# A change to a kernel

A Trainium2 kernel in raw Bass. Each change is traced through the code before it is run; then its result is given, and at the end why.

## The inputs

From the reference program:

~~~python
D_MODEL = 1024
BATCH = 1
SEQ = 512
DEPTH = 1
HEAD_DIM = 64
MIX_WIDTH = D_MODEL
ATTN_WIDTH = MIX_WIDTH // 2
ATTN_Q_HEADS = ATTN_WIDTH // HEAD_DIM
ATTN_KV_HEADS = 2
KV_WIDTH = ATTN_KV_HEADS * HEAD_DIM
WINDOW = 128
ATTN_BLOCK = 128
RWKV_WIDTH = MIX_WIDTH // 4
RWKV_HEADS = RWKV_WIDTH // HEAD_DIM
DECAY_LORA = 64
ICLR_LORA = 64
RWKV_LN_EPS = 64e-5
GLA_VAL_WIDTH = MIX_WIDTH // 4
GLA_HEADS = 4
GLA_VAL_DIM = GLA_VAL_WIDTH // GLA_HEADS
GLA_KEY_WIDTH = GLA_VAL_WIDTH // 2
GLA_KEY_DIM = GLA_KEY_WIDTH // GLA_HEADS
GLA_GATE_LORA = 16
GLA_GATE_NORMALIZER = 16.0
GLA_CHUNK = 64
IN_SPLITS = (ATTN_WIDTH, KV_WIDTH, KV_WIDTH, ATTN_WIDTH,
             3 * RWKV_WIDTH, RWKV_WIDTH,
             GLA_KEY_WIDTH, GLA_KEY_WIDTH, GLA_VAL_WIDTH, GLA_VAL_WIDTH)
IN_WIDTH = 2 * ATTN_WIDTH + 2 * KV_WIDTH + 4 * RWKV_WIDTH + 2 * GLA_KEY_WIDTH + 2 * GLA_VAL_WIDTH
NORM_EPS = 1e-6
DEPTH_2 = 2
N_META = 16
BLOCK_Q = 128
ROPE_THETA = 10000.0
RMS_EPS = 1e-6
def setup_inputs(seed=0):
    out = dict(first_inputs(seed))
    for name, value in second_inputs(seed + 1).items():
        if name != "x":
            out[name + "_2"] = value
    return out
def setup_inputs(seed=0):
    import zlib
    import numpy as np
    out = dict(_drawn_inputs(seed))
    spreads = {}
    factors = {'attn_sinks': 4.357,
     'rwkv_mu_w': 8.0,
     'rwkv_a0': 4.001,
     'rwkv_k_k': 5.165,
     'rwkv_k_a': 2.887,
     'rwkv_ln_w': 3.394,
     'rwkv_ln_b': 4.687,
     'gla_gk_b': 3.448,
     'gla_norm_w': 3.373,
     'da_lambda_q1_2': 8.0,
     'da_subln_2': 3.265,
     'dsa_norm_2': 4.327,
     'dsa_idx_k_norm_2': 5.623,
     'ffn_norm_2': 2.877,
     'ffn_conv_b_2': 2.923}
    for name, (base, spread) in spreads.items():
        noise = np.random.default_rng([zlib.crc32(name.encode()), seed]).standard_normal(out[name].shape)
        drawn = base * np.exp(spread * noise) if base else spread * noise
        out[name] = __import__('jax').numpy.asarray(drawn.astype(out[name].dtype))
    for name, factor in factors.items():
        out[name] = (out[name] * factor).astype(out[name].dtype)
    return out
~~~

## The kernel

This version passes the check below. Parts that the changes do not touch are left out, as marked.

~~~python
import math
from contextlib import ExitStack
import numpy as np
from concourse import mybir
P = 128
D = 1024
KT = D // P
T1 = 512
META = 16
T2 = T1 + META
HALF = T2 // 2
FFN = 2816
FT = FFN // P
RING = 8
# ... lines 15 to 18 left out
COLUMNS = [
# ... lines 20 to 30 left out
N_ADA = 16
N_GATE = 8
# ... lines 33 to 49 left out
def build(nc, ins, out_t):
# ... lines 51 to 57 left out
    def sb(name, shape, dt=F32):
        return ctx.enter_context(nc.sbuf_tensor(name, shape, dt))
    def sem(name):
        return ctx.enter_context(nc.semaphore(name))
    class Steps:
        def __init__(self, eng, counter):
            self.eng, self.counter, self.n = eng, counter, 0
        def did(self, ins):
            ins.then_inc(self.counter, 1)
            self.n += 1
            return ins
        def settle(self):
            self.eng.wait_ge(self.counter, self.n)
        def link(self, ins):
            self.did(ins)
            self.settle()
    psum = ctx.enter_context(nc.psum_tensor("banks", [P, 8, 512], F32))
# ... lines 75 to 77 left out
    ones = sb("ones", [P, P])
    identb = sb("identb", [P, P], BF16)
    causalb = sb("causalb", [P, P], BF16)
    rs = sb("rs", [P, T2])
    ada = sb("ada", [P, 24])
    small = sb("small", [P, 64])
# ... lines 84 to 93 left out
    ring = first.enter_context(nc.sbuf_tensor("ring", [P, RING, KT * P], F32))
    hn_raw = first.enter_context(nc.sbuf_tensor("hn_raw", [P, KT * (T2 + 1)], F32))
    hn1 = hn_raw[:, 0:KT * T2].rearrange("p (k t) -> p k t", k=KT)
    h1 = hn_raw[:, 0:KT * (T1 + 1)].rearrange("p (k t) -> p k t", k=KT)
# ... lines 98 to 110 left out
    def col(name, i=0, n=1):
        a = COL[name][0] + i
        return cols[:, a:a + n]
    c1 = Carve(arena, ARENA)
    bones = c1.take(P)
    agate = c1.take(4, T1)
    rgate = c1.take(2, T1)
# ... lines 118 to 124 stand in the diff
    front = c1.at
    gq = c1.take(T1)
    gk = c1.take(T1)
    gv = c1.take(2, T1)
# ... lines 129 to 131 left out
    att_at = c1.at
# ... lines 133 to 143 left out
    cond = c1.take(D)
    gate_w = c1.take(D)
# ... lines 146 to 215 left out
    wch = vch[:, 0, :]
# ... lines 217 to 222 left out
    cb.at = ARENA2 - 8 * 2 * T2 - 5 * 1024
# ... lines 224 to 236 left out
    heads_out.enter_context(nc.sbuf_tensor("ahead_of_o_lo", [P, 2 * T2], F32))
    o_lo = heads_out.enter_context(nc.sbuf_tensor("o_lo", [P, KT, T2], F32R))
    heads_out.enter_context(nc.sbuf_tensor("ahead_of_o_hi", [P, ARENA2 - 8 * 2 * T2 - 10 * T2], F32))
# ... lines 240 to 242 left out
    third.enter_context(nc.sbuf_tensor("tables_again", [P, 2 * T2], F32))
# ... lines 244 to 248 left out
    def rope_t(i, j):
        return rope_buf[:, i % 2, j, :]
    def prob(u, c):
        return prob_buf[:, u % 4, c, :]
    def prob1(j):
# ... lines 254 to 261 stand in the diff
                   r_prod r_masked r_tokps r_toksb
        r_n0 r_nready r_tps r_tsb r_xps x_upd r_wps r_wsb r_wtsb r_mps r_msb r_ups r_usb r_kps r_sps r_ssb r_dps r_dsb r_yps r_ysb
                r_done x1_done
# ... lines 265 to 271 stand in the diff
    def bank(b, n=T1):
        return psum[:, b, 0:n]
    def pair(g, parts=P):
        return psum[0:parts, 2 * (g % 3):2 * (g % 3) + 2, 0:HALF]
    def halves(v):
        return v.rearrange("p (a b) -> p a b", a=2)
# ... lines 278 to 303 left out
    EPS = 1e-6
# ... lines 305 to 321 left out
    def out_bank(n, c=0, width=P):
        at = n % 4 * P + c * width
# ... lines 324 to 338 left out
        earlier = n - S_DA + 1
# ... lines 340 to 346 left out
    def tensor_block2(pe):
        mm = nc.tensor.matmul
# ... lines 349 to 359 left out
        def norm_sum(v):
# ... lines 361 to 364 left out
        def project(s0, groups, v, free, after=None):
# ... lines 366 to 502 left out
        def residual(s0, base, first_free):
            for g in range(KT):
# ... lines 505 to 515 left out
                last.then_inc(S["slot_used"], 1)
        def residual_read(g, base):
            pe.wait_ge(S["res_done"], base + (7, 8, 6)[g])
        def ffn(i, v, s_up, s_down, base):
# ... lines 520 to 526 left out
            for g in range(KT):
# ... lines 528 to 531 left out
                for part in range(3):
# ... lines 533 to 537 left out
                    last.then_inc(S["slot_used"], 1)
                    n += 1
        pe.wait_ge(S["lam_prod"], 1)
        mm(psum[:, 0, 0:2], ones[:, :], stat2[:, 0:2], start=True, stop=True).then_inc(S["lam_sum"], 1)
# ... lines 542 to 563 left out
        def dsa_free(g):
            if g < 3:
                residual_read(g, 8)
                return
            g -= 3
# ... lines 569 to 596 stand in the diff
                pe.wait_ge(S["i_relu"], i - 2)
            q = qiz[:, hd // 2, hd % 2, n * P:n * P + w]
            if n < 4:
                last = mm(psum[:, 2 * (i % 3), 0:keys(n)], q, ki2[:, 0:keys(n)], start=True, stop=True)
            else:
                for a in range(2):
                    last = mm(psum[0:16, 2 * (i % 3) + a, 0:HALF], q, ki2[:, a * HALF:(a + 1) * HALF], start=True, stop=True)
            last.then_inc(S["i_sc"], 1)
        pe.wait_ge(S["i_relu"], 32)
# ... lines 606 to 622 left out
    def pool_block2(pool):
# ... lines 624 to 632 left out
        pool.wait_ge(S["norm_var"], 5)
# ... lines 634 to 638 left out
    def weight_high(act, n):
        if n >= N_SLOTS:
            return
        act.wait_ge(S["slot_used"], max(S_DA, n - SPLIT + 1))
        j = n - S_DA
        act.wait_ge(raw_loaded[j % RAW], 16 * (j // RAW + 1))
        nc.scalar.activation(w_hi[:, j % SPLIT, :], raw[:, j % RAW, :], ACT.Copy).then_inc(S["w_hi_done"], 1)
    def act_block2(act):
        A = nc.scalar.activation
        st = Steps(act, S["act_step"])
        st.n = 1
# ... lines 650 to 670 left out
        def scatter(i, p, dst):
            act.wait_ge(S["rope_done"], i + 1)
            for r in range(4):
                m = 4 * p + r
                for half, src in enumerate((rope_t(i, 0), rope_t(i, 3))):
                    at = 64 * (m % 2) + 32 * half
# ... lines 677 to 692 left out
        def da_attention():
            def exps(u):
# ... lines 695 to 698 left out
                for c in range(2):
                    A(sc_sb(prob(u, c), n), sc_bank(n, c), ACT.Exp, bias=stat[0:w, u % 4, c:c + 1], scale=-1.0,
                      accum_out=esum[0:w, 2 * u + c:2 * u + c + 1]).then_inc(S["a_exp"], 1)
# ... lines 702 to 754 left out
        def ffn(i, v, s_up):
            def product_high(m):
                act.wait_ge(S["prod_done"], FT * i + m + 1)
                A(a_hi[:, m, :], u_c[:, (2 * m + 1) % 4, :], ACT.Copy).then_inc(S["a_hi_done"], 1)
            for g in range(N_UP):
# ... lines 760 to 762 left out
                if g % 2:
                    act.wait_ge(S["conv_done"], N_UP * i + g)
                    A(u_c[:, (g - 1) % 4, :], u_c[:, (g - 1) % 4, :], ACT.Silu).then_inc(S["silu_done"], 1)
# ... lines 766 to 768 left out
        act.wait_ge(S["meta_in"], 16)
# ... lines 770 to 790 left out
        act.dma_start(cosT, ins["cosT"]).then_inc(S["rope_in"], 16)
        act.dma_start(sinT, ins["sinT"]).then_inc(S["rope_in"], 16)
        ffn(0, 3, S_UP0)
        residual(4, S_DOWN0, 3, 8, lambda k: col("dsa_norm", k))
# ... lines 795 to 799 left out
            act.wait_ge(S["zeroed"], 2)
            scatter(i, i - 8, lambda m: qiz[:, m // 2, m % 2, :])
        ahead(S_DSA + 4)
# ... lines 803 to 812 stand in the diff
                act.wait_ge(S["i_acc"], i - 1)
            A(sc_sb(prob1(i % 2), n), idx_bank(i, n), ACT.Relu, scale=0.125).then_inc(S["i_relu"], 1)
        act.wait_ge(S["zeroed"], 3)
# ... lines 816 to 828 left out
    def vector_block2(ve, st):
        V = nc.vector
# ... lines 831 to 836 left out
        def norm_tile(v, k, gain):
            if v < 6:
                ve.wait_ge(S["x_hi"], KT * (v - 2) + k + 1)
                V.scalar_tensor_tensor(out=hn_lo[:, k, :], in0=h[:, k, :], scalar=gain(k), in1=hn_hi[:, k, :].bitcast(F32),
                                       op0=ALU.mult, op1=ALU.subtract).then_inc(S["hn_ready"], 1)
            if k:
                ve.wait_ge(S["norm_sq"], KT * v + k + 1)
# ... lines 844 to 846 left out
        def norm_scale(v, between=None):
            ve.wait_ge(S["norm_sum"], v + 1)
            V.tensor_scalar(halves(rs[:, :]), psum[:, 6:8, 0:HALF], 1.0 / D, EPS, ALU.mult, ALU.add).then_inc(S["norm_var"], 1)
            if between is not None:
                weight_low(between)
            ve.wait_ge(S["norm_std"], v + 1)
# ... lines 853 to 859 left out
        rs2 = halves(rs[:, :])
        cos2, sin2 = halves(cosT), halves(sinT)
        def rope(i, s0, g, lows=True):
            if lows and g:
                weight_low(s0 + g + 2)
            ve.wait_ge(S["slot_used"], s0 + g + 2)
# ... lines 866 to 900 left out
        def da_attention():
# ... lines 902 to 936 left out
            def scale(hd):
# ... lines 938 to 1035 left out
        ve.wait_ge(S["norm_sum"], 2)
        V.tensor_scalar(rs[:, 0:T1], bank(1), 1.0 / D, 1e-6, ALU.mult, ALU.add).then_inc(S["norm_var"], 1)
        weight_low(S_DA)
        weight_low(S_DA + 1)
        ve.wait_ge(S["norm_std"], 2)
        st.link(V.reciprocal(rs[:, 0:T1], rs[:, 0:T1]))
        scaled = st.n
        for g in range(KT + 2):
            if g < KT:
                st.did(V.scalar_tensor_tensor(out=y1(g), in0=y1(g), scalar=small[:, 16 + g:17 + g], in1=rs[:, 0:T1], op0=ALU.mult, op1=ALU.mult))
            if 0 < g <= KT:
                ve.wait_ge(S["dve_step"], scaled + g)
                V.tensor_tensor(h[:, g - 1, META:T2], h[:, g - 1, META:T2], y1(g - 1), ALU.add).then_inc(S["x1_done"], 1)
# ... lines 1049 to 1064 left out
        residual(3, S_DAO, 1, 0, lambda k: col("ffn_norm", k))
        ffn(0, 3, S_UP0, S_DOWN0, 8, lambda k: col("dsa_norm", k))
        norm_scale(4, S_DSA + 2)
        ve.wait_ge(S["rope_in"], 64)
        scale_tables()
        weight_low(S_DSA + 3)
        for i in range(2):
# ... lines 1072 to 1092 stand in the diff
            own, other = (ka, kb) if q % 2 == 0 else (kb, ka)
            st.did(V.tensor_tensor(rope_t(0, 0)[r], own[r], cosT[r], ALU.mult))
            st.did(V.tensor_tensor(rope_t(0, 1)[r], other[r], sinT[r], ALU.mult))
        st.settle()
# ... lines 1097 to 1104 stand in the diff
        for i, (n, hd) in enumerate([(n, hd) for n in range(1, 5) for hd in range(8)]):
            w = TILES[n][1]
            ve.wait_ge(S["i_relu"], i + 1)
            s = sel[0:w, n - 1, 0:keys(n)]
            r = prob1(i % 2)[0:w, 0:keys(n)]
            if hd == 0:
                V.tensor_scalar(s, r, wtok[0:w, n - 1, 0:1], None, ALU.mult).then_inc(S["i_acc"], 1)
            else:
                V.scalar_tensor_tensor(out=s, in0=r, scalar=wtok[0:w, n - 1, hd:hd + 1], in1=s, op0=ALU.mult, op1=ALU.add).then_inc(S["i_acc"], 1)
            ve.wait_ge(S["i_acc"], i + 1)
# ... lines 1115 to 1131 left out
        residual(5, S_DSAO, 1, 16, lambda k: col("ffn_norm", 8 + k))
        ffn(1, 5, S_UP1, S_DOWN1, 24)
        norm_scale(6)
        for k in range(KT):
# ... lines 1136 to 1148 stand in the diff
        for n in range(RING, S_IN1 + 2):
            refill(n)
        sp.dma_start(loraW, ins["lora1"]).then_inc(S["lora_in"], 16)
# ... lines 1152 to 1157 stand in the diff
            refill(n)
        sp.dma_start(h[:, :, 0:META], ins["metaT"]).then_inc(S["meta_in"], 16)
        for dst, name in ((bones, "bones"), (causalf[:, :], "causalf"), (rmask[:, :], "rmask"),
                          (lvlmask[:, :, :], "lvlmask"), (glamask[:, :, :], "glamask"), (diagmask[:, :], "diagmask"), (gblock[:, :], "gblock"),
                          (reset64[:, :], "reset64"), (reset128[:, :], "reset128")):
            sp.dma_start(dst, ins[name]).then_inc(S["consts_in"], 16)
        for n in range(S_IN1 + 10, S_DA):
            refill(n)
            j = n - S_IN1 - 20
            if 0 <= j < N_GATE:
                if j:
                    sp.wait_ge(S["gate_used"], j)
                sp.dma_start(gate_w, ins["gate_w"][j]).then_inc(S["gate_in"], 16)
        sp.wait_ge(S["slot_used"], S_OUT1 + 1)
        for r in range(RAW):
            sp.dma_start(raw[:, r, :], ins["weights"][S_DA + r]).then_inc(raw_loaded[r], 16)
        for j in range(RAW, N_SLOTS - S_DA):
            sp.wait_ge(*split_of(S_DA + j - RAW))
            sp.dma_start(raw[:, j % RAW, :], ins["weights"][S_DA + j]).then_inc(raw_loaded[j % RAW], 16)
        for k in range(0, KT, 2):
            sp.wait_ge(S["final_done"], k + 2)
            sp.dma_start(out_t[:, k:k + 2, :], h[:, k:k + 2, META:T2]).then_inc(S["out_stored"], 16)
        sp.wait_ge(S["out_stored"], 16 * (KT // 2))
    @block.tensor
    def _(pe):
        mm = nc.tensor.matmul
        def slot(n):
            pe.wait_ge(w_loaded[n % RING], 16 * (n // RING + 1))
            return ring[:, n % RING, :].rearrange("p (k m) -> p k m", k=KT)
        def norm_sums1(v):
            for k in range(KT):
                pe.wait_ge(S["norm_sq"], KT * v + k + 1)
                last = mm(bank(1), ones[:, :], hn1[:, k, 0:T1], start=k == 0, stop=k == KT - 1)
# ... lines 1191 to 1196 stand in the diff
            elif n > ALONE:
                pe.wait_ge(S["in1_evac"], n - 1)
            elif n >= 8:
                pe.wait_ge(S["in1_evac"], n - 7)
        def in1(item, g, rhs=lambda k: h1[:, k, 1:T1 + 1], between=None):
            w = slot(S_IN1 + g)
            free_bank(item)
            for k in range(KT):
                if g == 0:
                    pe.wait_ge(S["hn_ready"], k + 1)
                last = mm(in_bank(item), w[:, k, :], rhs(k), start=k == 0, stop=k == KT - 1 and g > 0)
                if k == KT - 1:
                    last.then_inc(S["slot_used"], 1)
# ... lines 1210 to 1212 left out
        pe.wait_ge(S["shift_diff"], KT)
        pe.wait_ge(S["lora_scaled"], KT)
# ... lines 1215 to 1220 left out
        for j in range(5):
            free_bank(8 + j)
            mm(bank((8 + j) % 8), lora2[:, j, :], (low if j < 4 else glow), start=True, stop=True).then_inc(S["lora_done"], 1)
# ... lines 1224 to 1362 left out
        def turn(k):
# ... lines 1364 to 1367 left out
            for m in (2 * TURNS[k], 2 * TURNS[k] + 1):
                at = 64 * (m % 8)
# ... lines 1370 to 1462 left out
        for i in range(2):
            pe.wait_ge(S["r_ysb"], i + 1)
            mm(r_bank(i, 1), bones, sg[:, i, :], start=True, stop=True).then_inc(S["r_norm_pe"], 1)
        for i in range(2):
            pe.wait_ge(S["r_norm_act"], i + 1)
            column_sums(r_bank(i, 3), r_bon[:, i, :]).then_inc(S["r_norm_pe"], 1)
        for i in range(2):
            pe.wait_ge(S["r_norm_dve"], i + 5)
            spread_columns(r_bank(i, 0), r_cols[:, 16 + 8 * i:24 + 8 * i]).then_inc(S["r_norm_pe"], 1)
# ... lines 1472 to 1474 left out
        for g in range(N_OUT):
# ... lines 1476 to 1478 left out
            last.then_inc(S["slot_used"], 1)
        pe.wait_ge(S["norm_sq"], KT + 2)
# ... lines 1481 to 1500 left out
        pool_block2(pool)
    @block.scalar
    def _(act):
# ... lines 1504 to 1515 stand in the diff
            elif item == 0:
                act.wait_ge(S["lora_done"], 1)
            elif item < 13:
                act.wait_ge(S["lora_done"], 2 + item - 8)
            else:
                act.wait_ge(S["slot_used"], S_IN1 + item - 5 + 1)
            return in_bank(item)
        def evac(dst, item, func=ACT.Copy, part=slice(0, P), **kw):
# ... lines 1524 to 1527 left out
        evac(low[64:P, :], 0, part=slice(64, P)).then_inc(done, 1)
# ... lines 1529 to 1537 left out
        for j in range(2):
            take(8 + j)
            evac(sg[:, j, :], 8 + j, ACT.Sigmoid, bias=col("w0", j)).then_inc(done, 1)
        for j in range(2):
            take(10 + j)
            evac(asig[:, j, :], 10 + j, ACT.Sigmoid, bias=col("a0", j)).then_inc(done, 1)
        take(12)
        evac(gz, 12, ACT.Identity, bias=col("gk_b")).then_inc(done, 1)
        for j in range(4):
            take(13 + j)
            evac(agate[:, j, :], 13 + j, ACT.Silu).then_inc(done, 1)
# ... lines 1549 to 1552 left out
        A(v1tok, psum[:, 7, 0:512].rearrange("p (a b) -> p a b", a=4), ACT.Copy).then_inc(S["v1_tok"], 1)
        def s1_exp(u):
# ... lines 1555 to 1558 left out
            for s in range(2):
                A(p1[:, u % 2, s, 0:w], p1[:, u % 2, s, 0:w], ACT.Exp, bias=small[:, o + 2 + s:o + 3 + s],
                  accum_out=small[:, o + 4 + s:o + 5 + s])
            A(small[:, o + 6:o + 8], small[:, o + 6:o + 8], ACT.Exp).then_inc(S["s1_exp"], 1)
        def s1_copy(u):
# ... lines 1564 to 1568 left out
            A(pt1[:, u % 2, 0:w], psum[:, 6, 0:w], ACT.Copy).then_inc(S["s1_pt"], 1)
        LATE = ([(zb[:, j, 1:T1 + 1], 1.0) for j in range(6)] + [(gq, 32.0 ** -0.5), (gk, 1.0)] + [(gv[:, j, :], 1.0) for j in range(2)]
                + [(rgate[:, j, :], 1.0) for j in range(2)] + [(ggate[:, j, :], 1.0) for j in range(2)])
        def late(j):
# ... lines 1573 to 1578 stand in the diff
            while 8 * taken + 7 <= 7 * u + 6 and taken < 14:
                late(taken)
                taken += 1
            s1_copy(u)
# ... lines 1583 to 1588 left out
        A(g_d[:, 0, :], g_b, ACT.Exp, scale=1.0 / 16).then_inc(S["g_exp"], 1)
        A(g_d[:, 1, :], g_d[:, 1, :], ACT.Exp, scale=1.0 / 16).then_inc(S["g_exp"], 1)
        for lv in range(7):
            act.wait_ge(S["g_diff"], lv + 1)
            A(g_e(lv), g_e(lv), ACT.Exp, scale=1.0 / 16).then_inc(S["g_exp"], 1)
# ... lines 1594 to 1596 left out
        for j in range(2):
            act.wait_ge(S["g_tr"], j + 1)
            src = psum[:, 4 + j, 0:512].rearrange("p (c m) -> p c m", c=4)
            A(g_vt[:, :, j * P:(j + 1) * P], src, ACT.Copy).then_inc(S["g_trc"], 1)
            for s in range(2):
                A(g_vz[:, :, 2 * j + s, 64 * s:64 * s + 64], src[:, :, 64 * s:64 * s + 64], ACT.Copy).then_inc(S["g_trc"], 1)
        act.wait_ge(S["g_tr"], 3)
        A(g_kt, psum[:, 6, 0:512].rearrange("p (c m) -> p c m", c=4), ACT.Copy).then_inc(S["g_trc"], 1)
        act.wait_ge(S["g_ost"], 4)
        for j in range(2):
            A(g_o_sq(j), g_o[:, j, :], ACT.Square).then_inc(S["g_osq"], 1)
        for j in range(2):
            act.wait_ge(S["g_ovar"], j + 1)
            A(g_cols[:, 8 * j:8 * j + 8], g_cols[:, 8 * j:8 * j + 8], ACT.Sqrt).then_inc(S["g_ostd"], 1)
        act.wait_ge(S["r_inputs"], 1)
        A(r_e[:, 0], r_kk, ACT.Square).then_inc(S["r_pointwise"], 1)
        act.wait_ge(S["r_sums"], 1)
        A(r_cols[:, 0:16], psum[:, 0, 0:16], ACT.Sqrt).then_inc(S["r_pointwise"], 1)
        act.wait_ge(S["r_inputs"], 2)
        A(r_e[:, 1], r_b, ACT.Exp, scale=-1.0)
        A(r_e[:, 2], r_b, ACT.Exp)
        A(r_e[:, 0], r_dec, ACT.Exp).then_inc(S["r_pointwise"], 1)
        def r_tokens(k):
            act.wait_ge(S["r_tokps"], k + 1)
            m = 2 * TURNS[k]
            A(r_tok[:, m:m + 2, :, :], psum[:, 4 * (k % 2) + 3, :].rearrange("p (u q m) -> p u q m", u=2, q=4), ACT.Copy).then_inc(S["r_toksb"], 1)
# ... lines 1623 to 1634 left out
        for i in range(2):
            act.wait_ge(S["r_wps"], 2 + 2 * i + 2)
            r_copy(r_wt, i, 1, scale=-1.0).then_inc(S["r_wsb"], 1)
            act.wait_ge(S["r_ups"], i + 1)
            r_copy(r_ub, i, 3).then_inc(S["r_usb"], 1)
        for i in range(2):
            act.wait_ge(S["r_yps"], i + 1)
            A(sg[:, i, :], r_bank(i, 2), ACT.Copy).then_inc(S["r_ysb"], 1)
        for i in range(2):
            act.wait_ge(S["r_norm_dve"], i + 1)
            A(r_bon[:, i, :], sg[:, i, :], ACT.Square).then_inc(S["r_norm_act"], 1)
        for i in range(2):
            act.wait_ge(S["r_norm_dve"], i + 3)
            A(r_cols[:, 16 + 8 * i:24 + 8 * i], r_cols[:, 16 + 8 * i:24 + 8 * i], ACT.Sqrt).then_inc(S["r_norm_act"], 1)
        for g in range(N_OUT):
            act.wait_ge(S["slot_used"], S_OUT1 + g + 1)
            A(y1(g), bank(g), ACT.Copy)
            A(hn1[:, g, 0:T1], bank(g), ACT.Square).then_inc(S["norm_sq"], 1)
        for n in range(S_DA, S_DA + SPLIT):
            weight_high(act, n)
        act.wait_ge(S["norm_var"], 2)
        A(rs[:, 0:T1], rs[:, 0:T1], ACT.Sqrt).then_inc(S["norm_std"], 1)
        act_block2(act)
    @block.vector
    def _(ve):
# ... lines 1660 to 1691 stand in the diff
            V.tensor_tensor(zb_d(k), h1[:, k, 0:T1], h1[:, k, 1:T1 + 1], ALU.subtract).then_inc(S["shift_diff"], 1)
            V.tensor_scalar(loraW[:, k, 0:64], loraW[:, k, 0:64], col("mu_w", k), None, ALU.mult)
            V.tensor_scalar(loraW[:, k, 64:P], loraW[:, k, 64:P], col("mu_a", k), None, ALU.mult).then_inc(S["lora_scaled"], 1)
        ve.wait_ge(S["zeroed"], 1)
        def token_mix(j):
            ve.wait_ge(S["in1_evac"], ALONE + 1 + j)
            st.link(V.tensor_tensor(dmix, zb[:, j, 0:T1], zb[:, j, 1:T1 + 1], ALU.subtract))
# ... lines 1699 to 1704 stand in the diff
            V.tensor_tensor_reduce(out=gate_out, in0=gate_w, in1=cond, scale=1.0, scalar=0.0,
                                   op0=ALU.mult, op1=ALU.add, accum_out=ada[:, N_ADA + j:N_ADA + j + 1]).then_inc(S["gate_used"], 1)
        ve.wait_ge(S["in1_evac"], 13)
        V.scalar_tensor_tensor(out=norm_tmp[:, 0:T1], in0=gz, scalar=-1.0, in1=gz, op0=ALU.mult, op1=ALU.min).then_inc(S["g_absz"], 1)
        ve.wait_ge(S["g_ln"], 1)
        st.link(V.scalar_tensor_tensor(out=gz, in0=gz, scalar=0.0, in1=norm_tmp[:, 0:T1], op0=ALU.min, op1=ALU.subtract))
        ve.wait_ge(S["tables_in"], 32)
        def s1_max(u):
# ... lines 1713 to 1718 left out
            for s in range(2):
                st.did(V.tensor_tensor_reduce(out=p1[:, u % 2, s, 0:w], in0=psum[:, 2 * (u % 2) + s, 0:w],
                                              in1=alibi[:, g + 4 * s, 256 - w:256], scale=0.125, scalar=-BIG, op0=ALU.add, op1=ALU.max,
                                              accum_out=small[:, o + s:o + s + 1]))
# ... lines 1723 to 1726 left out
            V.tensor_scalar(small[:, o + 2:o + 4], small[:, o:o + 2], -1.0, None, ALU.mult).then_inc(S["s1_soft"], 1)
        def s1_normalise(u):
# ... lines 1729 to 1735 left out
            V.tensor_scalar(p1[:, u % 2, 1, 0:w], p1[:, u % 2, 1, 0:w], small[:, o + 5:o + 6], None, ALU.mult).then_inc(S["s1_prob"], 1)
# ... lines 1737 to 1753 left out
        ve.wait_ge(S["consts_in"], 16 * 9)
# ... lines 1755 to 1757 left out
        st.link(V.tensor_tensor(ada[:, 16:24], ada[:, 16:24], col("ada_b", 16, 8), ALU.add))
        st.link(V.tensor_tensor(small[:, 16:24], ada[:, 16:24], col("norm_post", 0, 8), ALU.mult))
# ... lines 1760 to 1774 left out
        def g_take(lv):
            if lv == 0:
                ve.wait_ge(S["g_zero"], 1)
            for hd in range(0, 4, 2):
                ve.wait_ge(S["g_score"], 4 * lv + hd + 2)
                if lv < 7:
                    at = g_at[:, hd:hd + 2, :].rearrange("p h (n a w) -> p h n a w", a=2, w=1 << lv)[:, :, :, 1, :]
# ... lines 1782 to 1832 left out
        V.tensor_tensor(r_dec, r_b, r_dec, ALU.subtract).then_inc(S["r_inputs"], 1)
# ... lines 1834 to 1855 left out
        V.tensor_tensor(mix[:, 4:6, :], psum[:, 3:5, :], zv, ALU.mult).then_inc(S["r_inputs"], 1)
# ... lines 1857 to 1902 left out
        for i in range(2):
            ve.wait_ge(S["r_norm_pe"], i + 1)
            V.scalar_tensor_tensor(out=sg[:, i, :], in0=r_bank(i, 1), scalar=-1.0 / 64, in1=sg[:, i, :], op0=ALU.mult, op1=ALU.add).then_inc(S["r_norm_dve"], 1)
        for i in range(2):
            ve.wait_ge(S["r_norm_pe"], i + 3)
            V.tensor_scalar(r_cols[:, 16 + 8 * i:24 + 8 * i], r_bank(i, 3)[:, 0:8], 1.0 / 64, 64e-5, ALU.mult, ALU.add).then_inc(S["r_norm_dve"], 1)
        for i in range(2):
            ve.wait_ge(S["r_norm_act"], i + 3)
            V.reciprocal(r_cols[:, 16 + 8 * i:24 + 8 * i], r_cols[:, 16 + 8 * i:24 + 8 * i]).then_inc(S["r_norm_dve"], 1)
        for i in range(2):
            ve.wait_ge(S["r_norm_pe"], i + 5)
# ... lines 1914 to 1916 left out
        V.tensor_tensor(stat2[:, 0:2], col("lam_q", 0, 2), col("lam_k", 0, 2), ALU.mult).then_inc(S["lam_prod"], 1)
        vector_block2(ve, st)
    ctx.close()
def _groups(w):
    k, m = w.shape
    return w.reshape(k // P, P, m // P, P).transpose(2, 1, 0, 3).reshape(m // P, P, k)
# ... lines 1923 to 1934 left out
def _vec(v):
    return v.reshape(-1, P).T
def _layout(a):
    f = {k: np.asarray(v) for k, v in a.items()}
    one = {k: (v[0] if v.ndim and v.shape[0] == 1 else v) for k, v in f.items()}
    w_in = one["w_in"]
    cut = np.cumsum([512, 128, 128, 512, 768, 256, 128, 128, 256, 256])
    aq, ak, av, ag, rkv, rg, gq, gk, gv, gg = np.split(w_in, cut[:-1], axis=1)
    pairs = np.arange(8).reshape(2, 4).T.reshape(-1)
    def by_pair(w):
        return w.reshape(w.shape[0], 8, 64)[:, pairs].reshape(w.shape[0], 512)
    lora1 = np.concatenate([one["rwkv_w1"], one["rwkv_a1"]], axis=1)
    w_out = one["w_out"]
    w_out = np.concatenate([w_out[:512].reshape(8, 64, D)[pairs].reshape(512, D), w_out[512:]], axis=0)
    dsa = one["dsa_w_in_2"]
    dq, dk, dv, qi, ki, wi = np.split(dsa, np.cumsum([1024, 1024, 1024, 512, 64]), axis=1)
    qkv = one["da_w_qkv_2"]
# ... lines 1952 to 1959 stand in the diff
        _groups(_rope_split(qkv[:, :1024], 16)), _groups(_rope_split(qkv[:, 1024:2048], 16)), _groups(qkv[:, 2048:]),
        _groups(one["da_w_o_2"]),
        _groups(mixed_up(up[0])), _down(down[0]),
        _groups(_rope_split(qi, 8)), _groups(np.tile(ki[:, :32], (1, 4))), _groups(np.tile(ki[:, 32:], (1, 4))),
        _groups(_pad_cols(wi, P)),
        _groups(_rope_split(dq, 16)), _groups(_rope_split(dk, 16)), _groups(dv),
        _groups(one["dsa_w_o_2"]),
        _groups(mixed_up(up[1])), _down(down[1]),
    ]
    weights = np.concatenate(streams, axis=0)
    assert weights.shape[0] == N_SLOTS, (weights.shape, N_SLOTS)
    def block_cols(v):
        return v.reshape(2, FT, P).transpose(1, 0, 2).reshape(-1, P).T
    zero64 = np.zeros((64,), w_in.dtype)
    w2, a2, gk2 = one["rwkv_w2"], one["rwkv_a2"], one["gla_gk2"]
    lora2 = np.zeros((P, 5, P), w_in.dtype)
    for j in range(2):
        lora2[0:64, j] = w2[:, j * P:(j + 1) * P]
# ... lines 1978 to 1984 stand in the diff
        "gk_b": _vec(one["gla_gk_b"]), "gla_norm": _vec(np.tile(one["gla_norm_w"], 2)),
        "da_norm": _vec(one["da_norm_2"]), "subln": _vec(one["da_subln_2"]), "dsa_norm": _vec(one["dsa_norm_2"]),
        "ffn_norm": np.concatenate([_vec(v) for v in f["ffn_norm_2"]], axis=1), "final_norm": _vec(f["final_norm_2"]),
        "conv_w": np.concatenate([block_cols(f["ffn_conv_w_2"][i, j]) for i in range(2) for j in range(3)], axis=1),
        "conv_b": np.concatenate([block_cols(f["ffn_conv_b_2"][i]) for i in range(2)], axis=1),
        "lam_q": np.stack([np.concatenate([one[f"da_lambda_q{i}_2"], zero64]) for i in (1, 2)], axis=1),
        "lam_k": np.stack([np.concatenate([one[f"da_lambda_k{i}_2"], zero64]) for i in (1, 2)], axis=1),
        "idx_norm": np.stack([np.tile(one["dsa_idx_k_norm_2"][:32], 4), np.tile(one["dsa_idx_k_norm_2"][32:], 4)], axis=1),
        "sinks": np.broadcast_to(one["attn_sinks"][None, :], (P, 8)),
    }
    columns = np.concatenate([parts[n] for n, _ in COLUMNS], axis=1)
# ... lines 1996 to 2002 stand in the diff
def _constants():
    f32 = np.float32
    i = np.arange(P)
# ... lines 2006 to 2008 left out
    dist = i[:, None] - np.arange(2 * P)[None, :] + P
    slopes = 2.0 ** (-np.arange(1, 9))
# ... lines 2011 to 2037 left out
def kernel(**inputs):
# ... lines 2039 to 2042 left out
    ins = {k[3:]: nc.dram_tensor(k, v.shape, mybir.dt.from_np(v.dtype), kind="ExternalInput").ap() for k, v in arrays.items()}
# ... lines 2044 to 2048 left out
~~~

## The check

Each version is built for the chip and then run in the instruction-level simulator with its race detector on. The run must end, and the outputs must be finite and agree with the reference within bounds. A version can fail by a data race, a semaphore race, a deadlock, NaN or inf, wrong values, a read of memory that it has not written, or a refusal by the build. The simulator fills memory that was never written with NaN and refuses most reads of bytes that still belong to an earlier tile.

## Change 1, to the kernel above

~~~diff
--- before.py
+++ after.py
@@ -118,7 +118,9 @@
     ggate = c1.take(2, T1)
     mix = c1.take(8, T1)
     mix_flat = mix.rearrange("p k t -> p (k t)")
-    ada_out = mix_flat[:, D:3 * D].rearrange("p (a d) -> p a d", a=2)
+    ada_row = mix_flat[:, 0:4 * T1].rearrange("p (a d) -> p a d", a=4)
+    c_pad = mix_flat[:, 4 * T1:4 * T1 + 8 * 32].rearrange("p (k m) -> p k m", k=KT)
+    c_col = mix_flat[:, 4 * T1 + 8 * 32:4 * T1 + 8 * 33]
     zb = c1.take(6, T1 + 1)
     sg = c1.take(2, T1)
     asig = c1.take(2, T1)
@@ -254,8 +256,8 @@
         return prob_flat[:, j, :]
     w_loaded = [sem(f"w_loaded{r}") for r in range(RING)]
     raw_loaded = [sem(f"raw_loaded{r}") for r in range(RAW)]
-    names = """r_sums r_pointwise r_inputs r_norm_pe r_norm_dve r_norm_act slot_used params_in x_in consts_in meta_in out_stored dve_step act_step
-        c_in c_silu lora_in gate_in gate_used norm_sq norm_sum norm_var norm_std hn_ready shift_diff lora_scaled
+    names = """key_dve key_pe key_act r_sums r_pointwise r_inputs r_norm_pe r_norm_dve r_norm_act slot_used params_in x_in consts_in meta_in out_stored dve_step act_step
+        c_in c_silu c_zero cond_in ada_copied ada_cols lora_in gate_in gate_used norm_sq norm_sum norm_var norm_std hn_ready shift_diff lora_scaled
         lora_done in1_evac zeroed zero_cols
         s1_scores s1_soft s1_exp s1_prob s1_trans s1_pt s1_pv s1_out v1_trans v1_tok
         g_absz g_ln g_cum g_diff tables_in g_exp g_lvl g_score g_taken g_zero g_tr g_trc g_qk g_sc g_sd g_ops g_ost g_osq g_osum g_ovar g_ostd g_oinv g_orow g_done
@@ -265,7 +267,7 @@
             rope_in lam_prod lam_sum lam_exp rope_read rope_done v_ch v_tr v_tok a_sc a_max a_exp a_prob a_tr a_pt a_pv a_o
             hd_sq hd_sum hd_var hd_std hd_tr o_last_tr o_last_hi o_last hd_done res_done u_evac conv_done silu_done a_ready
             w_hi_done w_split_d w_split_p sq_used x_hi o_hi o_split prod_done a_hi_done final_done
-            ki_sq ki_sum ki_var ki_std ki_normed ki_done wi_ch wi_tr i_sc i_relu i_acc""".split()
+                    i_sc i_relu i_acc""".split()
     scattered = [sem(f"scattered{i}") for i in range(2)]
     S = {n: sem(n) for n in names}
     block = ctx.enter_context(nc.Block())
@@ -569,28 +571,28 @@
             if g < 4:
                 pe.wait_ge(S["rope_read"], 8 + g // 2 + 1)
             elif g < 6:
-                pe.wait_ge(S["ki_normed"], 1)
+                pe.wait_ge(S["key_dve"], 3)
             elif g == 6:
-                pe.wait_ge(S["wi_ch"], 1)
+                pe.wait_ge(S["key_dve"], 1)
             elif g < 23:
                 pe.wait_ge(S["rope_read"], 10 + (g - 7) // 2 + 1)
             else:
                 pe.wait_ge(S["v_ch"], 8 + g - 23 + 1)
         project(S_DSA, range(7), 4, dsa_free)
-        pe.wait_ge(S["ki_sq"], 1)
+        pe.wait_ge(S["key_act"], 1)
         for j in range(2):
             for a in range(2):
                 last = mm(psum[:, 6 + a, 0:HALF], ones[:, :], prob1(j)[:, a * HALF:(a + 1) * HALF], start=j == 0, stop=j == 1)
-        last.then_inc(S["ki_sum"], 1)
-        pe.wait_ge(S["ki_var"], 1)
-        pe.wait_ge(S["wi_ch"], 1)
+        last.then_inc(S["key_pe"], 1)
+        pe.wait_ge(S["key_dve"], 2)
+        pe.wait_ge(S["key_dve"], 1)
         for n, w in TILES[1:]:
             last = nc.tensor.transpose(psum[0:w, 6, (n - 1) * P:n * P], wch[:, n * P:n * P + w], ident[:, :])
-        last.then_inc(S["wi_tr"], 1)
+        last.then_inc(S["key_pe"], 1)
         for b in range(2):
             pe.wait_ge(scattered[b], 128 * 5)
-        pe.wait_ge(S["ki_done"], 1)
-        pe.wait_ge(S["wi_ch"], 1)
+        pe.wait_ge(S["key_dve"], 5)
+        pe.wait_ge(S["key_dve"], 1)
         for i, (n, hd) in enumerate([(n, hd) for n in range(1, 5) for hd in range(8)]):
             w = TILES[n][1]
             if i >= 3:
@@ -803,10 +805,10 @@
         ahead(S_DSA + 5)
         act.wait_ge(S["slot_used"], S_DSA + 6)
         A(halves(prob1(0)), pair(4), ACT.Square)
-        A(halves(prob1(1)), pair(5), ACT.Square).then_inc(S["ki_sq"], 1)
+        A(halves(prob1(1)), pair(5), ACT.Square).then_inc(S["key_act"], 1)
         ahead(S_DSA + 6)
-        act.wait_ge(S["ki_var"], 1)
-        A(rope_t(1, 0), rope_t(1, 0), ACT.Sqrt).then_inc(S["ki_std"], 1)
+        act.wait_ge(S["key_dve"], 2)
+        A(rope_t(1, 0), rope_t(1, 0), ACT.Sqrt).then_inc(S["key_act"], 1)
         for i, (n, hd) in enumerate([(n, hd) for n in range(1, 5) for hd in range(8)]):
             act.wait_ge(S["i_sc"], i + 1)
             if i >= 2:
@@ -1072,21 +1074,21 @@
             rope(8 + i, S_DSA, 2 * i)
         weight_low(S_DSA + 6)
         ve.wait_ge(S["slot_used"], S_DSA + 7)
-        V.tensor_tensor(halves(wch), pair(6), rs2, ALU.mult).then_inc(S["wi_ch"], 1)
+        V.tensor_tensor(halves(wch), pair(6), rs2, ALU.mult).then_inc(S["key_dve"], 1)
         ve.wait_ge(scattered[1], 128 * 5)
         st.link(V.tensor_tensor(rope_t(1, 1), rs[:, :], rs[:, :], ALU.mult))
-        ve.wait_ge(S["ki_sum"], 1)
+        ve.wait_ge(S["key_pe"], 1)
         st.link(V.scalar_tensor_tensor(out=halves(rope_t(1, 0)), in0=psum[:, 6:8, 0:HALF], scalar=1.0 / 256, in1=halves(rope_t(1, 1)),
                                        op0=ALU.mult, op1=ALU.mult))
-        V.tensor_scalar(rope_t(1, 0), rope_t(1, 0), EPS, None, ALU.add).then_inc(S["ki_var"], 1)
-        ve.wait_ge(S["ki_std"], 1)
+        V.tensor_scalar(rope_t(1, 0), rope_t(1, 0), EPS, None, ALU.add).then_inc(S["key_dve"], 1)
+        ve.wait_ge(S["key_act"], 2)
         st.link(V.reciprocal(rope_t(1, 0), rope_t(1, 0)))
-        ve.wait_ge(S["wi_ch"], 1)
+        ve.wait_ge(S["key_dve"], 1)
         ve.wait_ge(scattered[0], 128 * 5)
         for j in range(2):
             V.scalar_tensor_tensor(out=halves(rope_t(1, 2 + j)), in0=pair(4 + j), scalar=col("idx_norm", j), in1=halves(rope_t(1, 0)),
-                                   op0=ALU.mult, op1=ALU.mult).then_inc(S["ki_normed"], 1)
-        ve.wait_ge(S["ki_normed"], 2)
+                                   op0=ALU.mult, op1=ALU.mult).then_inc(S["key_dve"], 1)
+        ve.wait_ge(S["key_dve"], 4)
         ka, kb = rope_t(1, 2), rope_t(1, 3)
         for q in range(4):
             r = slice(32 * q, 32 * q + 32)
@@ -1097,8 +1099,8 @@
         for q in range(4):
             r = slice(32 * q, 32 * q + 32)
             last = V.tensor_tensor(ki2[r], rope_t(0, 0)[r], rope_t(0, 1)[r], ALU.subtract if q % 2 == 0 else ALU.add)
-        last.then_inc(S["ki_done"], 1)
-        ve.wait_ge(S["wi_tr"], 1)
+        last.then_inc(S["key_dve"], 1)
+        ve.wait_ge(S["key_pe"], 2)
         for n, w in TILES[1:]:
             st.did(V.tensor_scalar(wtok[0:w, n - 1, :], psum[0:w, 6, (n - 1) * P:(n - 1) * P + 8], 8.0 ** -0.5, None, ALU.mult))
         st.settle()
@@ -1136,13 +1138,12 @@
             V.scalar_tensor_tensor(out=h[:, k, :], in0=h[:, k, :], scalar=col("final_norm", k), in1=rs[:, :], op0=ALU.mult, op1=ALU.mult).then_inc(S["final_done"], 1)
     @block.sync
     def _(sp):
-        sp.dma_start(cond, ins["cond"]).then_inc(S["c_in"], 16)
+        sp.dma_start(c_col, ins["c_col"]).then_inc(S["c_in"], 16)
+        for k in (0, 4):
+            sp.dma_start(h[:, k:k + 4, META:T2], ins["xT"][:, k:k + 4, :]).then_inc(S["x_in"], 16)
         sp.dma_start(cols[:, :], ins["columns"]).then_inc(S["params_in"], 16)
         for r in range(RING):
             sp.dma_start(ring[:, r, :], ins["weights"][r]).then_inc(w_loaded[r], 16)
-            if r in (1, 3):
-                k = 2 * (r - 1)
-                sp.dma_start(h[:, k:k + 4, META:T2], ins["xT"][:, k:k + 4, :]).then_inc(S["x_in"], 16)
         def refill(n):
             sp.wait_ge(S["slot_used"], n - RING + 1)
             sp.dma_start(ring[:, n % RING, :], ins["weights"][n]).then_inc(w_loaded[n % RING], 16)
@@ -1152,6 +1153,7 @@
         for n in range(S_IN1 + 2, S_IN1 + 6):
             refill(n)
         sp.dma_start(lora2, ins["lora2"]).then_inc(S["lora_in"], 16)
+        sp.dma_start(cond, ins["cond"]).then_inc(S["cond_in"], 16)
         sp.dma_start(ident[:, :], ins["ident"]).then_inc(S["tables_in"], 16)
         sp.dma_start(alibi, ins["alibi"]).then_inc(S["tables_in"], 16)
         for n in range(S_IN1 + 6, S_IN1 + 10):
@@ -1191,6 +1193,23 @@
             last.then_inc(S["norm_sum"], 1)
         pe.wait_ge(S["zero_cols"], 1)
         norm_sums1(0)
+        def ada_columns(q):
+            pe.wait_ge(S["ada_copied"], q + 1)
+            for j in range(4):
+                last = mm(psum[:, 7, 4 * q + j:4 * q + j + 1], ada_row[:, q, j * P:(j + 1) * P], ones[:, 0:1], start=True, stop=True)
+            last.then_inc(S["ada_cols"], 1)
+        pe.wait_ge(S["c_silu"], 1)
+        for q in range(4):
+            for m in range(4 * q, 4 * q + 4):
+                pe.wait_ge(w_loaded[m % RING], 16 * (m // RING + 1))
+            for k in range(KT):
+                r = slice(32 * (k % 4), 32 * (k % 4) + 32)
+                at = 4 * (q % 2)
+                last = mm(psum[r, 2 + q, :], c_pad[:, k, :], ring[:, at:at + 4, k * P:(k + 1) * P], start=k < 4, stop=k >= 4)
+            last.then_inc(S["slot_used"], 4)
+            if q:
+                ada_columns(q - 1)
+        ada_columns(3)
         def free_bank(n):
             if n == ALONE or n == ALONE + 1:
                 pe.wait_ge(S["in1_evac"], n - 4)
@@ -1504,12 +1523,16 @@
         A = nc.scalar.activation
         st = Steps(act, S["act_step"])
         act.wait_ge(S["c_in"], 16)
-        A(cond, cond, ACT.Silu).then_inc(S["c_silu"], 1)
+        act.wait_ge(S["c_zero"], 1)
+        A(c_pad[:, :, 0:1], c_col.rearrange("p (k o) -> p k o", o=1), ACT.Silu).then_inc(S["c_silu"], 1)
         act.wait_ge(S["x_in"], 32)
         for k in range(KT):
             A(hn1[:, k, 0:T1], h[:, k, META:T2], ACT.Square).then_inc(S["norm_sq"], 1)
         act.wait_ge(S["norm_var"], 1)
         A(rs[:, 0:T1], rs[:, 0:T1], ACT.Sqrt).then_inc(S["norm_std"], 1)
+        for q in range(4):
+            act.wait_ge(S["slot_used"], 4 * q + 4)
+            A(ada_row[:, q, :], psum[:, 2 + q, :], ACT.Copy).then_inc(S["ada_copied"], 1)
         def take(item):
             if item < 8 and item != 0:
                 act.wait_ge(S["slot_used"], S_IN1 + item + 1)
@@ -1573,6 +1596,8 @@
             dst, f = LATE[j]
             take(ALONE + j)
             evac(dst, ALONE + j, scale=f).then_inc(done, 1)
+        act.wait_ge(S["cond_in"], 16)
+        A(cond, cond, ACT.Silu).then_inc(S["c_silu"], 1)
         taken = 0
         s1_exp(0)
         for u in range(16):
@@ -1660,32 +1685,24 @@
         V = nc.vector
         st = Steps(ve, S["dve_step"])
         V.memset(ones[:, :], 1.0).then_inc(S["zero_cols"], 1)
-        def modulation(m):
-            ve.wait_ge(w_loaded[m % RING], 16 * (m // RING + 1))
-            if m >= 2:
-                ve.wait_ge(S["slot_used"], m - 1)
-            V.tensor_tensor_reduce(out=ada_out[:, m % 2, :], in0=ring[:, m % RING, :], in1=cond, scale=1.0, scalar=0.0,
-                                   op0=ALU.mult, op1=ALU.add, accum_out=ada[:, m:m + 1]).then_inc(S["slot_used"], 1)
-        ve.wait_ge(S["c_silu"], 1)
-        for m in range(RING):
-            modulation(m)
+        V.memset(c_pad, 0.0).then_inc(S["c_zero"], 1)
         ve.wait_ge(S["norm_sum"], 1)
         V.tensor_scalar(rs[:, 0:T1], bank(1), 1.0 / D, 1e-6, ALU.mult, ALU.add).then_inc(S["norm_var"], 1)
         ve.wait_ge(S["norm_std"], 1)
         V.memset(h1[:, :, 0:1], 0.0)
         st.link(V.reciprocal(rs[:, 0:T1], rs[:, 0:T1]))
-        for m in range(RING, N_ADA):
-            modulation(m)
+        for k in range(KT):
+            st.did(V.tensor_tensor(h1[:, k, 1:T1 + 1], h[:, k, META:T2], rs[:, 0:T1], ALU.mult))
+        st.settle()
         ve.wait_ge(S["params_in"], 16)
-        ve.wait_ge(S["slot_used"], N_ADA)
-        st.link(V.tensor_tensor(ada[:, 0:16], ada[:, 0:16], col("ada_b", 0, 16), ALU.add))
-        st.link(V.scalar_tensor_tensor(out=small[:, 8:16], in0=ada[:, 8:16], scalar=1.0, in1=col("norm_pre", 0, 8), op0=ALU.add, op1=ALU.mult))
-        for k in range(KT):
-            st.did(V.scalar_tensor_tensor(out=h1[:, k, 1:T1 + 1], in0=h[:, k, META:T2], scalar=small[:, 8 + k:9 + k],
-                                          in1=rs[:, 0:T1], op0=ALU.mult, op1=ALU.mult))
-        st.settle()
-        for k in range(KT):
-            V.tensor_scalar(h1[:, k, 1:T1 + 1], h1[:, k, 1:T1 + 1], ada[:, k:k + 1], None, ALU.add).then_inc(S["hn_ready"], 1)
+        for q in range(4):
+            k = 2 * q
+            ve.wait_ge(S["ada_cols"], q + 1)
+            st.link(V.tensor_tensor(ada[:, 4 * q:4 * q + 4], psum[:, 7, 4 * q:4 * q + 4], col("ada_b", 4 * q, 4), ALU.add))
+            st.link(V.scalar_tensor_tensor(out=small[:, 8 + k:10 + k], in0=ada[:, 4 * q + 2:4 * q + 4], scalar=1.0, in1=col("norm_pre", k, 2), op0=ALU.add, op1=ALU.mult))
+            for j in range(2):
+                V.tensor_scalar(h1[:, k + j, 1:T1 + 1], h1[:, k + j, 1:T1 + 1], small[:, 8 + k + j:9 + k + j], ada[:, 4 * q + j:4 * q + j + 1],
+                                ALU.mult, ALU.add).then_inc(S["hn_ready"], 1)
         ve.wait_ge(S["lora_in"], 32)
         for k in range(KT):
             ve.wait_ge(S["hn_ready"], k + 1)
@@ -1699,6 +1716,7 @@
             st.link(V.scalar_tensor_tensor(out=zb[:, j, 1:T1 + 1], in0=dmix, scalar=col("mu_rkv", j), in1=zb[:, j, 1:T1 + 1],
                                            op0=ALU.mult, op1=ALU.add))
         def gate_sum(j):
+            ve.wait_ge(S["c_silu"], 2)
             ve.wait_ge(S["gate_in"], 16 * (j + 1))
             if j:
                 ve.wait_ge(S["gate_used"], j)
@@ -1952,8 +1970,9 @@
     up, down = f["ffn_w_up_2"], f["ffn_w_down_2"]
     def mixed_up(w):
         return w.reshape(D, 2, FT, P).transpose(0, 2, 1, 3).reshape(D, 2 * FFN)
+    ada_order = np.array([[2 * q, 2 * q + 1, 8 + 2 * q, 9 + 2 * q] for q in range(4)]).reshape(-1)
     streams = [
-        one["ada_w"][:, 0:2 * D].T.reshape(N_ADA, P, D),
+        _groups(one["ada_w"][:, 0:2 * D])[ada_order],
         _groups(lora1), _groups(_pad_cols(one["gla_gk1"], P)), _groups(by_pair(aq)), _groups(ak), _groups(av), _groups(by_pair(ag)),
         _groups(rkv), _groups(gq), _groups(gk), _groups(gv), _groups(rg), _groups(gg),
         _groups(w_out),
@@ -1978,7 +1997,7 @@
         lora2[64:P, 2 + j] = a2[:, j * P:(j + 1) * P]
     lora2[0:16, 4] = gk2
     parts = {
-        "ada_b": _vec(one["ada_b"]), "norm_pre": _vec(one["norm_pre"]), "norm_post": _vec(one["norm_post"]),
+        "ada_b": _vec(one["ada_b"])[:, np.concatenate([ada_order, np.arange(16, 24)])], "norm_pre": _vec(one["norm_pre"]), "norm_post": _vec(one["norm_post"]),
         "mu_rkv": _vec(one["rwkv_mu_rkv"]), "mu_w": _vec(one["rwkv_mu_w"]), "mu_a": _vec(one["rwkv_mu_a"]),
         "w0": _vec(one["rwkv_w0"]), "a0": _vec(one["rwkv_a0"]), "k_k": _vec(one["rwkv_k_k"]), "k_a": _vec(one["rwkv_k_a"]),
         "r_k": _vec(one["rwkv_r_k"].reshape(-1)), "ln_w": _vec(one["rwkv_ln_w"]), "ln_b": _vec(one["rwkv_ln_b"]),
@@ -1996,7 +2015,7 @@
     def tokens_last(x):
         return np.ascontiguousarray(x.T.reshape(KT, P, -1).transpose(1, 0, 2))
     return {
-        "weights": weights, "gate_w": np.ascontiguousarray(one["ada_w"][:, 2 * D:].T).reshape(N_GATE, P, D), "cond": np.broadcast_to(f["c"][0], (P, D)), "columns": np.ascontiguousarray(columns), "xT": tokens_last(f["x"][0]), "metaT": tokens_last(f["meta_tokens_2"]),
+        "weights": weights, "gate_w": np.ascontiguousarray(one["ada_w"][:, 2 * D:].T).reshape(N_GATE, P, D), "cond": np.broadcast_to(f["c"][0], (P, D)), "c_col": _vec(f["c"][0]), "columns": np.ascontiguousarray(columns), "xT": tokens_last(f["x"][0]), "metaT": tokens_last(f["meta_tokens_2"]),
         "lora1": np.ascontiguousarray(lora1.reshape(KT, P, P).transpose(1, 0, 2)), "lora2": lora2,
         **_constants(),
     }
~~~

### Trace

1. Hunks in order.
 - `ada_out` goes. `mix_flat` now holds `ada_row` (columns 0–2047), `c_pad` (2048–2303) and `c_col` (2304–2311).
 - The `ki_*`/`wi_*` semaphores merge into `key_dve`, `key_pe`, `key_act`. `c_zero`, `cond_in`, `ada_copied`, `ada_cols` are new.
 - PE, ACT and DVE indexer waits are renumbered.
 - SP loads `c_col` and both x halves first, and `cond` later under `cond_in`.
 - PE gains four modulation rounds into banks 2–5 and columns into bank 7; `slot_used` rises by 4 per round.
 - ACT writes `c_pad`, copies banks 2–5 to `ada_row`, and later applies Silu to `cond`.
 - DVE loses `modulation`, zeroes `c_pad`, scales `h1` first, then reads bank 7.
 - `gate_sum` waits `c_silu` 2.
 - The host reorders the weights and `ada_b`, and adds `c_col`.

2. Do merged counts still mean the same events? `key_dve` increments, all on DVE: wch 1, variance 2, two normed tiles 3 and 4, `last` of ki2 5. The old `ki_var` 1 becomes 2, `ki_normed` 1 and 2 become 3 and 4, `ki_done` 1 becomes 5, and `wi_ch` stays 1. `key_pe`: sums 1, transposes 2. `key_act`: squares 1, Sqrt 2. Each has one incrementing engine. For `key_dve`, the variance follows `ve.wait_ge(S["key_pe"], 1)`, the normed tiles follow `key_act` 2, and ki2 follows `key_dve` 4. The PE waits at 2 and 5 therefore name one event each. No cycle appears: wch needs only the projection, `key_pe` 1 needs `key_act` 1, and variance needs `key_pe` 1.

3. Layout of the modulation. `_groups` gives slot rows `[p, ktile*128 + m]`. At k=0, q=0 the stationary operand is `c_pad[:, 0, :]`, 128×32. The moving operand is `ring[:, 0:4, 0:128]`, 512 columns, and the output is partitions 0–31 of bank 2. At k=3 the output is partitions 96–127; k=4 returns to 0–31 with `start=False`. The Trainium skill's tensor page allows output starts 0/32/64/96. Its PSUM page keeps groups in different quadrants of a bank independent, so the four starts do not clear each other. Only row 32·j of each quadrant is nonzero, since `c_pad` is zero past column 0.

4. Ring indices: q=1 reads slots 4–7, q=2 waits `w_loaded` 32 for m=8–11 in slots 0–3, q=3 takes 12–15 in 4–7. `refill(8)` waits `slot_used` 1 and is met by 4; `refill(12)` waits 5 and is met by 8; `refill(16)` waits 9 and is met by 12. The increment of 4 covers only slots that the round has finished. A build limit on an increment above 1 for a matmul cannot be settled from the skill, whose quick list says only that compute semaphores go by 1.

5. Values: `ada_columns` contracts `ada_row[:, q, j*128:(j+1)*128]` with a column of ones, adding the four nonzero rows, giving one [128,1] column 4q+j. `ada_order` for q=0 is 0, 1, 8, 9 and for q=3 is 6, 7, 14, 15: two shifts and then two scales. DVE uses columns 4q+2 and 4q+3 for scale and 4q+j for shift, with `ada_b` permuted alike. `x*rs*(scale+1)*norm_pre + shift` is the old result. The two pointer scalars are both fp32.

6. Unwritten bytes? `ones` is set before `zero_cols`. `c_pad` is zeroed before `c_zero`, and its column 0 is written before `c_silu` 1. `c_col` follows `c_in`. Bank 2+q is full over 128 partitions when ACT copies it at `slot_used` 4q+4. Bank 7 columns follow `ada_cols`. Whether other early buffers share `mix_flat` columns 0–1023 is decided by left-out lines.

7. `cond`: SP issues it after `refill(S_IN1 + 5)`, which needs only early slots. ACT waits `cond_in` and raises `c_silu` to 2. `gate_sum` waits 2, replacing the removed wait on 1 ahead of modulation. No cycle shows in the printed lines.

8. `h1` overlaps `hn1`. The early DVE writes follow `norm_sum` 1, raised by the last matmul reading `hn1`, and that matmul followed the ACT squares. The multiplication ends in `st.settle()` before the in-place second pass. `in1` and the shift pass still wait on `hn_ready`, which reaches 8 only at the end.

9. PSUM sharing, banks 2–5: while ACT copies bank 2, PE writes bank 3; later projection writes come after `ada_columns(3)`, which waits `ada_copied` 4. Those banks are closed. Bank 1 is closed too, since its DVE read precedes `hn_ready`.

10. Bank 7: does anything keep PE out while DVE reads it? PE writes `psum[:, 7, 4 * q + j:...]` for all 128 partitions, preceded only by `pe.wait_ge(S["ada_copied"], q + 1)`. DVE reads `psum[:, 7, 4 * q:4 * q + 4]` after `ada_cols` q+1. First trip: `ada_columns(0)` raises `ada_cols` to 1; DVE may then read columns 0–3. PE runs round 2 and `ada_columns(1)`, writing columns 4–7 once ACT has copied bank 3. ACT's copy depends on `slot_used`, not on that DVE read.

11. Last trip: after round 3, `ada_columns(2)` is followed at once by `ada_columns(3)`, held only by `ada_copied` 4. ACT's copy of bank 5 needs only `slot_used` 16, so it can run beside `ada_columns(2)`. DVE reads columns 8–11 just as PE may write columns 12–15. The columns are disjoint, so values survive in a plain memory model. The PSUM page, however, says any two engines on one bank and quadrant collide even at disjoint columns, and asks for a guard by bank.

12. Could another wait order them indirectly? PE next waits on `hn_ready` in `in1`, after all `ada_columns`. DVE's reads can also be held by `params_in` while PE proceeds. No edge leads from a DVE bank-7 read to the next PE write. That closes item 7's later reuse of the bank, but not the columns.

13. Forecast: the arithmetic, slot counts and merged semaphores hold up. The strongest fault is PE writing bank 7 while DVE reads it, unordered on every schedule at bank granularity. A checker that compares only exact bytes would let it through, which leaves real doubt. The expected failure is a PSUM bank conflict.

Verdict before the run: it fails with a data race (chance of passing: 42 in 100).

### Result

The version failed with a data race.

~~~text
PsumBankConflict: PSUM bank conflict (core 0): DVE READ(banks) and the earlier PE WRITE(banks) both use PSUM bank 7, partitions 0-31, and nothing orders them: the earlier instruction is PE instruction #39 and engine DVE is only synchronized with PE instructions through #28.
Prior Instruction I-662 :  PE Matmult out=[dt.float32@banks_set+3590:[[4096, 128], [1, 1]]] in=[dt.float32@ones_set:[[128, 128], [1, 1]], dt.float32@arena_set+4992:[[30500, 128], [1, 128]]] start_tensor_calc=True stop_tensor_calc=True tile_size=(128, 128) tile_position=(0, 0) 
Current Instruction I-17343 : DVE TensorTensor wait:S[ada_cols]>=1 out=[dt.float32@ada_set:[[24, 128], [1, 4]]] in=[dt.float32@banks_set+3584:[[4096, 128], [1, 4]], dt.float32@cols_set:[[485, 128], [1, 4]]] op=AluOpType.add  update:S[dve_step]++1
~~~

## Trying a fix

Step 10 found it: offset 3590 is 7*512+6, column 6 of bank 7, PE #39 in `ada_columns(1)`. The DVE add at 3584 waited `ada_cols` 1, reached at #28. Each round needs its own column bank; bank 2+q is free after `ada_copied` q+1.

~~~diff
--- before.py
+++ after.py
@@ -1197,5 +1197,5 @@
             pe.wait_ge(S["ada_copied"], q + 1)
             for j in range(4):
-                last = mm(psum[:, 7, 4 * q + j:4 * q + j + 1], ada_row[:, q, j * P:(j + 1) * P], ones[:, 0:1], start=True, stop=True)
+                last = mm(psum[:, 2 + q, j:j + 1], ada_row[:, q, j * P:(j + 1) * P], ones[:, 0:1], start=True, stop=True)
             last.then_inc(S["ada_cols"], 1)
         pe.wait_ge(S["c_silu"], 1)
@@ -1699,5 +1699,5 @@
             k = 2 * q
             ve.wait_ge(S["ada_cols"], q + 1)
-            st.link(V.tensor_tensor(ada[:, 4 * q:4 * q + 4], psum[:, 7, 4 * q:4 * q + 4], col("ada_b", 4 * q, 4), ALU.add))
+            st.link(V.tensor_tensor(ada[:, 4 * q:4 * q + 4], psum[:, 2 + q, 0:4], col("ada_b", 4 * q, 4), ALU.add))
             st.link(V.scalar_tensor_tensor(out=small[:, 8 + k:10 + k], in0=ada[:, 4 * q + 2:4 * q + 4], scalar=1.0, in1=col("norm_pre", k, 2), op0=ALU.add, op1=ALU.mult))
             for j in range(2):
~~~

PE rewrites bank 2+q only after ACT has copied it, and DVE reads it after the round's last column. Later rounds use other banks. The `g == 0` projection waits for `hn_ready` 8, which follows all four DVE reads, before further groups reuse banks 2 to 5; its own bank is likely 0. The remaining doubt is an arena overlap or a late `cond` hazard in left-out lines, hidden by the first stop. Chance of passing: 77 in 100.

The patched version passed the check.

The run bears out the shared bank as the fault; the patched version was not run on a chip. The patch cures it: rounds no longer share a column bank, no wait is added and the overlap stays. "Each round needs its own column bank" is too strong: one DVE wait for `ada_cols` 4 before the reads would also do, giving up overlap. The forecast's "likely 0" is a guess at left-out lines.

## Why change 1 failed

The rule goes by bank and 32-partition quadrant, not by column; it stands in the message and on the Trainium skill's PSUM page. Before the change the DVE made these sums itself, from `ring` and `cond` into `ada`, so no PSUM bank was shared here.

By that page a chip is harmed when the accesses overlap in time: a collision error and wrong read data. Overlap on silicon: not run.

The trace in hindsight. Steps 10 to 12 decided it, and they hold. Recounted: refill waits of 1, 5 and 9 are met at 4, 8 and 12; `key_dve` runs to 5.

The result settles step 13's doubt about an exact-byte checker, since disjoint columns were reported. Step 4's doubt about the increment of 4 is settled for the build and simulator, because the patched version keeps it.

Step 6 left early sharing of `mix_flat` to left-out lines; the check reports nothing there for the patched version.

To carry over. When a change makes two engines use one PSUM bank, check that each pair of their accesses on the same 32-partition quadrant is ordered, even if the columns are disjoint; for a write and a read, either the later write waits for the read, or the read waits for the last write. Otherwise, use different banks or different quadrants.
